# A change to a kernel

A Trainium2 kernel in raw Bass. Each change is traced through the code before it is run; then its result is given, and at the end why.

## The inputs

From the reference program:

~~~python
D_MODEL = 1024
BATCH = 1
SEQ = 512
DEPTH = 2
HEAD_DIM = 128
RET_HEADS = 4
MOBA_HEADS = 4
FOX_HEADS = 8
RET_WIDTH = RET_HEADS * HEAD_DIM
MOBA_WIDTH = MOBA_HEADS * HEAD_DIM
FOX_WIDTH = FOX_HEADS * HEAD_DIM
RET_CHUNK = 128
MOBA_BLOCK = 256
MOBA_TOPK = 3
MOBA_Q_CHUNK = 32
FOX_Q_BLOCK = 128
N_REL_BUCKETS = 32
REL_MAX_DISTANCE = 128
ROPE_BASE = 10000.0
RMS_EPS = 1e-6
GN_EPS = 1e-5
NEG = -1e30
FFN_HIDDEN = ((8 * D_MODEL + 3 * 256 - 1) // (3 * 256)) * 256
N_EVEN = (DEPTH + 1) // 2
N_ODD = DEPTH // 2
EVEN_IN = 4 * RET_WIDTH + 3 * MOBA_WIDTH
ODD_IN = 3 * FOX_WIDTH + FOX_HEADS
kernel_name = "hybrid_retention_moba_fox_block"
_drawn_inputs = setup_inputs
def setup_inputs(seed: int = 0) -> dict:
    key = jax.random.key(seed)
    ks = jax.random.split(key, 15)
    f32 = jnp.float32
    def w(k, shape, fan_in):
        return jax.random.normal(k, shape, f32) * (fan_in ** -0.5)
    def gain(k, shape):
        return 1.0 + 0.05 * jax.random.normal(k, shape, f32)
    return {
        "x": jax.random.normal(ks[0], (BATCH, SEQ, D_MODEL), f32),
        "rel_bias": 0.5 * jax.random.normal(ks[1], (N_REL_BUCKETS, MOBA_HEADS), f32),
        "norm_mix_pre": gain(ks[2], (DEPTH, D_MODEL)),
        "norm_mix_post": gain(ks[3], (DEPTH, D_MODEL)),
        "norm_ffn_pre": gain(ks[4], (DEPTH, D_MODEL)),
        "norm_ffn_post": gain(ks[5], (DEPTH, D_MODEL)),
        "even_w_in": w(ks[6], (N_EVEN, D_MODEL, EVEN_IN), D_MODEL),
        "even_gn": gain(ks[7], (N_EVEN, RET_WIDTH)),
        "even_w_out": w(ks[8], (N_EVEN, RET_WIDTH + MOBA_WIDTH, D_MODEL), RET_WIDTH + MOBA_WIDTH),
        "odd_w_in": w(ks[9], (N_ODD, D_MODEL, ODD_IN), D_MODEL),
        "odd_b_forget": 2.0 + 0.5 * jax.random.normal(ks[10], (N_ODD, FOX_HEADS), f32),
        "odd_w_out": w(ks[11], (N_ODD, FOX_WIDTH, D_MODEL), FOX_WIDTH),
        "ffn_w_in": w(ks[12], (DEPTH, D_MODEL, 2 * FFN_HIDDEN), D_MODEL),
        "ffn_w_out": w(ks[13], (DEPTH, FFN_HIDDEN, D_MODEL), FFN_HIDDEN),
    }
def setup_inputs(seed=0):
    import zlib
    import numpy as np
    out = dict(_drawn_inputs(seed))
    spreads = {}
    factors = {}
    for name, (base, spread) in spreads.items():
        noise = np.random.default_rng([zlib.crc32(name.encode()), seed]).standard_normal(out[name].shape)
        drawn = base * np.exp(spread * noise) if base else spread * noise
        out[name] = __import__('jax').numpy.asarray(drawn.astype(out[name].dtype))
    for name, factor in factors.items():
        out[name] = (out[name] * factor).astype(out[name].dtype)
    return out
~~~

## The kernel

This version passes the check below. Parts that the changes do not touch are left out, as marked.

~~~python
from contextlib import ExitStack
import numpy as np
import concourse.bass as bass
from concourse import mybir
F32 = mybir.dt.float32
F32R = mybir.dt.float32r
BF16 = mybir.dt.bfloat16
ALU = mybir.AluOpType
ACT = mybir.ActivationFunctionType
AX_X = mybir.AxisListType.X
P = 128
SEQ, DIM, HEAD = 512, 1024, 128
TILES = SEQ // P
KT = DIM // P
RET, MOBA, FOX = 4, 4, 8
# ... lines 16 to 22 left out
SCALE = HEAD ** -0.5
DIFFS = SEQ + P
WARM = (10, 3, 3)
QUERY_ORDER = (3, 0, 2, 1)
RING = 4
# ... lines 28 to 36 stand in the diff
GATE1 = QK1 + 2 * FOX
V1 = GATE1 + 1
OUT1 = V1 + 8
FIN1 = OUT1 + 8
FOUT1 = FIN1 + 2 * FT
N_CHUNKS = FOUT1 + FT
AFTER = [QK0, FIN0, QK1, FIN1, N_CHUNKS]
def build(nc, x_in, weights, norms, gn_gain, rel_bias, forget_bias, ident_in, mask_in, decay_in,
# ... lines 45 to 47 left out
    bias_rows = nc.dram_tensor("bias_rows", [MOBA, P, DIFFS], F32, kind="Internal")
    with ExitStack() as ctx:
        def sb(name, shape, dt=F32):
            return ctx.enter_context(nc.sbuf_tensor(name, shape, dt))
        def sem(name):
            return ctx.enter_context(nc.semaphore(name))
        arena_at = (nc.sbuf_base + 31) // 32 * 32
        sb("arena", [P, 90 * 256 + 8])
        def arena(name, shape, kib, dt=F32):
            return nc.alloc_sbuf_tensor_at(name, shape, dt, offset=arena_at + kib * 1024)
        ret_qk = arena("ret_qk", [P, 2 * RET, SEQ], 0)
        moba_qk = arena("moba_qk", [P, 2 * MOBA, SEQ], 16)
        ret_v = arena("ret_v", [P, TILES, RET * HEAD], 32)
        moba_v = arena("moba_v", [P, TILES, MOBA * HEAD], 40)
        ret_gate = arena("ret_gate", [P, TILES, RET * HEAD], 48)
        decay = arena("decay", [P, RET, SEQ], 56)
        rel = arena("rel", [P, MOBA, SEQ], 64)
        gn = arena("gn", [P, RET * HEAD], 72)
# ... lines 66 to 70 left out
        rel_table = arena("rel_table", [P, MOBA], 86)
# ... lines 72 to 75 left out
        select_r = arena("select_r", [P, FOX * P], 68, F32R)
        f_hi = arena("f_hi", [P, SEQ], 72, F32R)
        f_lo = arena("f_lo", [P, SEQ], 74, F32R)
        gate_work = arena("gate_work", [P, 5, SEQ], 78)
        prod_hi = arena("prod_hi", [P, FT, SEQ], 0, F32R)
# ... lines 81 to 94 stand in the diff
        masks = sb("masks", [P, 2 * P], BF16)
        sum_post, rstd_post = sb("sum_post", [P, 16]), sb("rstd_post", [P, 16])
        sum_pre, rstd_pre = sb("sum_pre", [P, 16]), sb("rstd_pre", [P, 16])
        minus_half = sb("minus_half", [P, 4])
        gn_mean, gn_sum, gn_rstd = (sb(n, [P, 4 * RET]) for n in ("gn_mean", "gn_sum", "gn_rstd"))
        units = TILES * (MOBA + FOX)
        minus_max, row_sum, row_rec = (sb(n, [P, units]) for n in ("minus_max", "row_sum", "row_rec"))
        forget_b = sb("forget_b", [P, 1])
        ps = ctx.enter_context(nc.psum_tensor("ps", [P, 8, SEQ], F32))
        raw_landed = [sem(f"raw_landed{i}") for i in range(RING)]
        hi_done, lo_done, chunk_used = sem("hi_done"), sem("lo_done"), sem("chunk_used")
        x_landed = [sem(f"x_landed{t}") for t in range(TILES)]
        ident_landed, tables_landed = sem("ident_landed"), sem("tables_landed")
        rel_in_landed, rotary_landed = sem("rel_in_landed"), sem("rotary_landed")
        gain_pre_landed, gain_post_landed = sem("gain_pre_landed"), sem("gain_post_landed")
        select_landed, select_ready = sem("select_landed"), sem("select_ready")
        y_done, post_summed, post_rstd, x_updated = (
            sem(n) for n in ("y_done", "post_summed", "post_rstd", "x_updated"))
        pre_summed, pre_rstd, normed, h_turned, h_hi_done, h_ready = (
# ... lines 114 to 119 stand in the diff
        forget_logit, forget_log, f_ready, f_spread = (
            sem(n) for n in ("forget_logit", "forget_log", "f_ready", "f_spread"))
        ret_scored, ret_decayed, ret_out, ret_centred, ret_summed, ret_rstd, ret_normed, ret_y = (
            sem(n) for n in ("ret_scored", "ret_decayed", "ret_out", "ret_centred", "ret_summed",
                             "ret_rstd", "ret_normed", "ret_y"))
        scored, logits, exped, probs, probs_turned, probs_t_ready = (
            sem(n) for n in ("scored", "logits", "exped", "probs", "probs_turned", "probs_t_ready"))
        head_done, head_hi, head_ready = sem("head_done"), sem("head_hi"), sem("head_ready")
        silu_done, product_done, product_hi, product_ready = (
            sem(n) for n in ("silu_done", "product_done", "product_hi", "product_ready"))
        vec_step, act_step, pool_step = sem("vec_step"), sem("act_step"), sem("pool_step")
        stored = sem("stored")
# ... lines 132 to 135 left out
        def _(sp):
# ... lines 137 to 148 left out
            with nc.sync.Fori(1, groups) as g:
                for i in range(RING):
                    sp.wait_ge(lo_done, g * RING + (i + 1 - RING))
                    sp.dma_start(w_raw[:, i], weights[g * RING + i]).then_inc(raw_landed[i], 16)
            for c in range(groups * RING, N_CHUNKS):
                sp.wait_ge(lo_done, c + 1 - RING)
# ... lines 155 to 160 left out
        def _(pool):
            steps = [0]
            def low(c, group=0):
                pool.wait_ge(hi_done, group * RING + (c + 1))
                nc.gpsimd.tensor_tensor(w_lo[:, c % RING], w_raw[:, c % RING],
                                        w_hi[:, c % RING].bitcast(F32), ALU.subtract).then_inc(lo_done, 1)
            def lows(c0, c1):
                n = (c1 - c0) // RING
                if n > 1:
                    with nc.gpsimd.Fori(0, n) as g:
                        for i in range(RING):
                            low(c0 + i, g)
                    c0 += n * RING
                for c in range(c0, c1):
                    low(c)
# ... lines 176 to 192 left out
            def boundary(b):
# ... lines 194 to 201 left out
                post_rstds(b, 3)
                if b < 4:
                    low(AFTER[b] + 2)
                pre_rstds(b, 3)
                if b < 4:
# ... lines 207 to 213 stand in the diff
                nc.gpsimd.tensor_tensor(ret_gate[:, t, :], ret_gate[:, t, :], gn[:], ALU.mult).then_inc(gate_scaled, 1)
            for h in range(RET):
                pool.wait_ge(ret_summed, TILES * (h + 1))
                rstd(gn_rstd[:, 4 * h:4 * h + 4], gn_sum[:, 4 * h:4 * h + 4], HEAD, GN_EPS, ret_rstd)
# ... lines 218 to 224 stand in the diff
                at = AFTER[b] + RING
            lows(at, N_CHUNKS)
            boundary(4)
        @block.scalar
        def _(act):
# ... lines 230 to 234 left out
            def high(c, group=0):
                if c >= RING:
                    act.wait_ge(chunk_used, group * RING + (c + 1 - RING))
                act.wait_ge(raw_landed[c % RING], group * 16 + 16 * (c // RING + 1))
                nc.scalar.activation(w_hi[:, c % RING], w_raw[:, c % RING], ACT.Copy).then_inc(hi_done, 1)
            def highs(c0, c1):
                n = (c1 - c0) // RING
                if n > 1:
                    with nc.scalar.Fori(0, n) as g:
                        for i in range(RING):
                            high(c0 + i, g)
                    c0 += n * RING
                for c in range(c0, c1):
                    high(c)
            def sum_post_squares(b, t):
# ... lines 250 to 252 left out
                else:
                    act.wait_ge(chunk_used, AFTER[b])
# ... lines 255 to 258 left out
                nc.scalar.activation(squares[:], ps[:, 2 * t:2 * t + 2, :], ACT.Square,
                                     accum_out=sum_post[:, q:q + 1]).then_inc(post_summed, 1)
            def sum_pre_squares(b, t):
# ... lines 262 to 268 left out
                elif t:
# ... lines 270 to 272 left out
            def turned_high(b, t):
                act.wait_ge(h_turned, 4 * b + t + 1)
                nc.scalar.activation(h_hi[:, :, cols(t)],
                                     ps[:, 2 * t:2 * t + 2, :].rearrange("p a (k s) -> p (a k) s", s=P),
                                     ACT.Copy).then_inc(h_hi_done, 1)
            def boundary(b):
# ... lines 279 to 286 left out
                if b == 0:
                    high(AFTER[b])
                if b < 4:
                    turned_high(b, 0)
                if 0 < b < 4:
                    high(AFTER[b])
                if b < 4:
                    if b:
                        high(AFTER[b] + 1)
                    turned_high(b, 1)
                    if b == 0:
                        high(AFTER[b] + 1)
                    high(AFTER[b] + 2)
                sums(2, False, True)
                if b < 4:
                    high(AFTER[b] + 3)
                sums(3, True, True)
# ... lines 304 to 310 stand in the diff
                    act.wait_ge(x_updated, 4 * b)
                    act.dma_start(gain_post[:], norms[b, 1].partition_broadcast(P)).then_inc(gain_post_landed, 16)
            def head_high(hd):
                act.wait_ge(head_done, hd + 1)
                nc.scalar.activation(h_hi[:, hd % KT, :], ps[:, 5 + 2 * (hd % 2), :], ACT.Copy).then_inc(head_hi, 1)
            def attention(heads, unit0, head0, also={}):
                n_units = TILES * heads
                for n in range(n_units + 7):
                    if n < n_units:
                        u, i = unit0 + n, QUERY_ORDER[n % TILES]
                        act.wait_ge(logits, u + 1)
                        nc.scalar.activation(work[:, n % 4, 0:(i + 1) * P], work[:, n % 4, 0:(i + 1) * P],
                                             ACT.Exp, bias=minus_max[:, u:u + 1], scale=-1.0,
                                             accum_out=row_sum[:, u:u + 1]).then_inc(exped, 1)
                    m = n - 3
                    if 0 <= m < n_units:
                        h, i, u = m // TILES, QUERY_ORDER[m % TILES], unit0 + m
                        act.wait_ge(probs_turned, u + 1)
                        if h >= 2:
                            act.wait_ge(head_done, head0 + h - 1)
                        elif unit0 == 0:
                            act.wait_ge(ret_out, RET - 1 + h)
                        nc.scalar.activation(probs_t[:, h % 2, 0:i + 1, cols(i)],
                                             ps[:, 4 + 2 * (u % 2), 0:(i + 1) * P].rearrange("p (j q) -> p j q", q=P),
                                             ACT.Copy).then_inc(probs_t_ready, 1)
                    m = n - 6
                    if m >= 0 and m % TILES == 3:
                        head_high(head0 + m // TILES)
                    if n in also:
                        also[n]()
            def ffn(c0, tile0):
                def pair(p, gate_bank, group=0, step=0):
                    at = group * step
                    high(c0 + RING + 2 * p, group if step else 0)
                    high(c0 + RING + 2 * p + 1, group if step else 0)
                    act.wait_ge(chunk_used, group * RING * bool(step) + (c0 + 2 * p + 2))
                    if tile0 + p >= 2:
                        act.wait_ge(product_done, at + (tile0 + p - 1))
                    nc.scalar.activation(work[:, p % 2, :], ps[:, gate_bank, :], ACT.Silu).then_inc(silu_done, 1)
                    act.wait_ge(product_done, at + (tile0 + p + 1))
                    nc.scalar.activation(prod_hi[:, at + p, :] if step else prod_hi[:, p, :],
                                         work[:, 2 + p % 2, :], ACT.Copy).then_inc(product_hi, 1)
                pair(0, 0)
                pair(1, 2)
                with nc.scalar.Fori(0, (FT - 2) // 2) as g:
                    pair(2, 1, g, 2)
                    pair(3, 5, g, 2)
# ... lines 358 to 364 stand in the diff
            act.dma_start(forget_b[0:FOX, :], forget_bias).then_inc(tables_landed, 16)
            highs(QK0 + RING, QK0 + 3 * RING)
            act.wait_ge(rel_copied, 1)
            act.dma_start(bias_rows.ap(), bias_row[0:MOBA, :].unsqueeze(1).to_broadcast([MOBA, P, DIFFS])).then_inc(rel_stored, 16)
# ... lines 369 to 378 stand in the diff
                    n = TILES * h + t
                    if n:
# ... lines 381 to 390 stand in the diff
            highs(FOUT0 + RING, QK1)
            boundary(2)
            act.dma_start(select[0:FOX, :], select_in).then_inc(select_landed, 16)
            highs(QK1 + RING, GATE1 + RING + 1)
            act.wait_ge(forget_logit, 1)
            own(nc.scalar.activation(gate_work[0:FOX, 3, :], gate_work[0:FOX, 2, :], ACT.Exp))
            nc.scalar.activation(gate_work[0:FOX, 2, :], gate_work[0:FOX, 3, :], ACT.Ln, bias=1.0).then_inc(forget_log, 1)
            highs(GATE1 + RING + 1, OUT1 + RING - 1)
            def copy_v(*tiles):
                for t in tiles:
                    if t < TILES - 1:
                        act.wait_ge(v_done, t + 1)
                    else:
                        act.wait_ge(chunk_used, OUT1)
                    nc.scalar.activation(fox_v[:, t, SEQ:2 * SEQ], ps[:, 4 + t, :], ACT.Copy).then_inc(fox_v_read, 1)
            attention(FOX, TILES * MOBA, KT, {2: lambda: copy_v(0, 2), 3: lambda: copy_v(1, 3), 4: lambda: high(OUT1 + RING - 1)})
            highs(OUT1 + RING, FIN1)
            boundary(3)
            ffn(FIN1, FT)
            highs(FOUT1 + RING, N_CHUNKS)
            boundary(4)
        @block.vector
        def _(vec):
            steps = [0]
            def own(ins):
                steps[0] += 1
                ins.then_inc(vec_step, 1)
                vec.wait_ge(vec_step, steps[0])
            def post(b, t):
                q = 4 * (b - 1) + t
                row = work[:, 2 * (t % 2):2 * (t % 2) + 2, :].rearrange("p a s -> p (a s)")
                vec.wait_ge(gain_post_landed, 16 * b)
                vec.wait_ge(post_rstd, q + 1)
                if t >= 2:
                    vec.wait_ge(x_updated, q - 1)
                    if b < 4:
                        vec.wait_ge(h_turned, 4 * b + t - 1)
# ... lines 428 to 431 left out
            def pre(b, t):
                q = 4 * b + t
                row = work[:, 2 * (t % 2):2 * (t % 2) + 2, :].rearrange("p a s -> p (a s)")
                vec.wait_ge(gain_pre_landed, 16 * (b + 1))
                vec.wait_ge(pre_rstd, q + 1)
                if b:
                    vec.wait_ge(x_updated, q - 3)
                elif t >= 2:
                    vec.wait_ge(h_turned, q - 1)
# ... lines 441 to 443 left out
            def turned_low(b, t):
                vec.wait_ge(h_hi_done, 4 * b + t + 1)
# ... lines 446 to 448 left out
            def boundary(b):
                if b in (2, 4):
                    vec.wait_ge(product_ready, FT * b // 2)
# ... lines 452 to 471 left out
            def evacuate(to, bank, scale=None):
                if scale is None:
                    ins = nc.vector.tensor_copy(to, ps[:, bank, :])
                else:
                    ins = nc.vector.tensor_scalar(to, ps[:, bank, :], scale, None, ALU.mult)
                ins.then_inc(evacuated, 1)
            def head_low(hd):
                vec.wait_ge(head_hi, hd + 1)
                nc.vector.tensor_tensor(h_lo[:, hd % KT, :], ps[:, 5 + 2 * (hd % 2), :],
                                        h_hi[:, hd % KT, :].bitcast(F32), ALU.subtract).then_inc(head_ready, 1)
            def attention(heads, unit0, head0, table, also={}):
                n_units = TILES * heads
                for n in range(n_units + 8):
                    if n < n_units:
                        u, h, i = unit0 + n, n // TILES, QUERY_ORDER[n % TILES]
                        vec.wait_ge(scored, u + 1)
                        if n >= 4:
                            vec.wait_ge(probs_turned, u - 3)
                        nc.vector.tensor_tensor_reduce(
                            work[:, n % 4, 0:(i + 1) * P], ps[:, u % 4, 0:(i + 1) * P], table(h, i),
                            -1.0, float(np.finfo(np.float32).max), ALU.add, ALU.min,
                            minus_max[:, u:u + 1]).then_inc(logits, 1)
                    m = n - 1
                    if 0 <= m < n_units:
                        u, i = unit0 + m, QUERY_ORDER[m % TILES]
                        vec.wait_ge(exped, u + 1)
                        own(nc.vector.reciprocal(row_rec[:, u:u + 1], row_sum[:, u:u + 1]))
                        nc.vector.tensor_scalar(work[:, m % 4, 0:(i + 1) * P], work[:, m % 4, 0:(i + 1) * P],
                                                row_rec[:, u:u + 1], None, ALU.mult).then_inc(probs, 1)
                    m = n - 7
                    if m >= 0 and m % TILES == 3:
                        head_low(head0 + m // TILES)
                    if n in also:
                        also[n]()
            def ffn(c0, tile0):
                def pair(p, up_bank, group=0, step=0):
                    at = group * step
                    vec.wait_ge(silu_done, at + (tile0 + p + 1))
                    if tile0 + p >= 2:
                        vec.wait_ge(product_ready, at + (tile0 + p - 1))
                    nc.vector.tensor_tensor(work[:, 2 + p % 2, :], work[:, p % 2, :], ps[:, up_bank, :],
                                            ALU.mult).then_inc(product_done, 1)
                    vec.wait_ge(product_hi, at + (tile0 + p + 1))
                    tile = at + p if step else p
# ... lines 516 to 523 left out
            vec.wait_ge(rotary_landed, 16)
            for i in range(2 * RET):
                vec.wait_ge(chunk_used, QK0 + i + 1)
                to, bank = ret_qk[:, i, :], ps[:, i % 4, :]
                nc.vector.tensor_tensor(to, bank, rotary[:, 0, :], ALU.mult).then_inc(turned_parts, 1)
                if i:
                    vec.wait_ge(evacuated, i)
                nc.vector.tensor_tensor(turned[0:64, :], ps[64:128, i % 4, :], rotary[64:128, 1, :],
                                        ALU.mult).then_inc(turned_parts, 1)
                nc.vector.tensor_tensor(turned[64:128, :], ps[0:64, i % 4, :], rotary[0:64, 1, :],
                                        ALU.mult).then_inc(turned_parts, 1)
                vec.wait_ge(turned_parts, 3 * (i + 1))
                nc.vector.tensor_tensor(to, to, turned[:], ALU.add).then_inc(evacuated, 1)
                if i == RING:
                    vec.wait_ge(rel_rows_done, 2)
                    nc.vector.tensor_copy(bias_row[0:MOBA, :].rearrange("h (a s) -> h a s", a=2),
                                          ps[0:MOBA, 6:8, 0:DIFFS // 2]).then_inc(rel_copied, 1)
# ... lines 541 to 552 stand in the diff
                for j in range(TILES):
                    vec.wait_ge(ret_scored, 4 * h + j + 1)
                    if h >= 2:
                        vec.wait_ge(ret_out, h - 1)
                    nc.vector.tensor_tensor(probs_t[:, h % 2, j, 0:SEQ - j * P], ps[:, j, 0:SEQ - j * P],
# ... lines 558 to 560 left out
            def centre(h):
                bank, mean = by_tile(ps[:, 4 + 2 * (h % 2), :]), gn_mean[:, 4 * h:4 * h + 4]
                vec.wait_ge(ret_out, h + 1)
                own(nc.vector.tensor_reduce(mean, bank, AX_X, ALU.add))
                own(nc.vector.tensor_scalar(mean, mean, 1.0 / HEAD, None, ALU.mult))
                nc.vector.tensor_tensor(by_tile(ret_y_rows[:, h, :]), bank, mean.unsqueeze(2).to_broadcast([P, TILES, HEAD]),
                                        ALU.subtract).then_inc(ret_centred, 1)
            def norm(h):
                y = by_tile(ret_y_rows[:, h, :])
                vec.wait_ge(ret_rstd, h + 1)
                vec.wait_ge(ret_centred, h + 1)
                nc.vector.tensor_tensor(
                    y, y, gn_rstd[:, 4 * h:4 * h + 4].unsqueeze(2).to_broadcast([P, TILES, HEAD]),
                    ALU.mult).then_inc(ret_normed, 1)
            for h in range(RET):
                decays(h)
                if h:
                    centre(h - 1)
# ... lines 579 to 590 stand in the diff
                        vec.wait_ge(chunk_used, g * 4 + (QK1 + i + 1))
                        evacuate(fox_qk[:, g * 4 + i, :], i, scale)
            vec.wait_ge(select_landed, 16)
            nc.vector.tensor_copy(select_r[0:FOX, :], select[0:FOX, :]).then_inc(select_ready, 1)
            z, low, neg, one, total = (gate_work[0:FOX, n, :] for n in range(5))
            vec.wait_ge(chunk_used, GATE1 + 1)
            own(nc.vector.tensor_scalar(z, ps[0:FOX, 4, :], forget_b[0:FOX, :], None, ALU.add))
# ... lines 598 to 600 left out
            vec.wait_ge(forget_log, 1)
# ... lines 602 to 606 left out
            vec.wait_ge(chunk_used, V1 + 4)
            for t in range(TILES):
                evacuate(fox_v[:, t, 0:SEQ], t)
            for h in range(FOX):
                vec.wait_ge(f_spread, h + 1)
                evacuate(minus_f[:, h, :], h % TILES)
            attention(FOX, TILES * MOBA, KT, lambda h, i: minus_f[:, h, 0:(i + 1) * P])
# ... lines 614 to 617 left out
        def _(pe):
# ... lines 619 to 623 left out
            def column_chunk(c, bank, at=slice(0, SEQ)):
                for k in range(KT):
                    last = exact(ps[:, bank, at], [w[:, c % RING, cols(k)] for w in (w_hi, w_lo)],
                                 [h[:, k, at] for h in (h_hi, h_lo)], k == 0, k == KT - 1)
                return last
            def row_chunk(c, k0, n_k, banks, tiles=range(TILES), source=(h_hi, h_lo), done=None):
                for kk in range(2):
                    k = k0 + kk
                    for t in tiles:
                        last = exact(ps[:, banks[t], :], [s[:, k, cols(t)] for s in source],
                                     [w[:, c % RING, kk * SEQ:(kk + 1) * SEQ] for w in (w_hi, w_lo)],
                                     k == 0, k == n_k - 1)
                        if done is not None and k == n_k - 1 and t < TILES - 1:
                            last.then_inc(done, 1)
                return last
            def turn(b, t):
                pe.wait_ge(normed, 4 * b + t + 1)
                for k in range(KT):
                    last = nc.tensor.transpose(ps[:, 2 * t + k // 4, cols(k % 4)],
                                               work[:, 2 * (t % 2) + k // 4, cols(k % 4)], ident[:])
                last.then_inc(h_turned, 1)
            def first_columns(b):
                c0 = AFTER[b]
                pe.wait_ge(h_ready, 4 * b + 2)
                for i in range(RING):
# ... lines 649 to 651 left out
                    pe.wait_ge(lo_done, c0 + i + 1)
                    column_chunk(c0 + i, i, slice(0, SEQ // 2))
                pe.wait_ge(h_ready, 4 * b + 4)
                for i in range(RING):
                    column_chunk(c0 + i, i, slice(SEQ // 2, SEQ)).then_inc(chunk_used, 1)
            def rows(c0, n, n_k, banks, source=(h_hi, h_lo), ready=None, k0=0):
                for i in range(n):
                    if ready is not None:
                        ready(k0 + 2 * i + 1)
                    pe.wait_ge(lo_done, c0 + i + 1)
                    row_chunk(c0 + i, k0 + 2 * i, n_k, banks, source=source).then_inc(chunk_used, 1)
            def last_rows(b, k0, n_k, banks, source=(h_hi, h_lo)):
                c0 = AFTER[b] - RING
                for t in range(TILES):
                    for i in range(RING):
                        if t == 0:
                            pe.wait_ge(lo_done, c0 + i + 1)
                        if b < 4 and t == TILES - 1 and i in (0, 2):
                            turn(b, i // 2)
                        last = row_chunk(c0 + i, k0 + 2 * i, n_k, banks, (t,), source)
                        if t == TILES - 1:
                            last.then_inc(chunk_used, 1)
                        elif i == RING - 1:
                            last.then_inc(y_done, 1)
            halves = [[2 * t + half for t in range(TILES)] for half in range(2)]
            def filler(heads, unit0, c0):
                def tile(t):
                    if t == 0:
                        pe.wait_ge(logits, unit0 + TILES * heads)
                        pe.wait_ge(lo_done, c0 + 1)
                    row_chunk(c0, 0, KT, halves[0], (t,))
                last = TILES * heads
                return {last + 1: lambda: tile(0), last + 2: lambda: tile(1)}
            def project_out(b, c0, head0):
                def ready(k):
                    pe.wait_ge(head_ready, head0 + k + 1)
                row_chunk(c0, 0, KT, halves[0], (2, 3)).then_inc(chunk_used, 1)
                rows(c0 + 1, 3, KT, halves[0], ready=ready, k0=2)
                last_rows(b, 0, KT, halves[1])
            def ffn(b, c_in, c_out, tile0):
                first_columns(b)
                with nc.tensor.Fori(0, (2 * FT - RING) // RING) as g:
                    for i in range(RING):
                        p = (RING + i) // 2
                        pe.wait_ge(product_done, g * 2 + (tile0 + p - 1 + i % 2))
                        pe.wait_ge(lo_done, g * RING + (c_in + RING + i + 1))
                        column_chunk((c_in + i) % RING, 2 * i + 1).then_inc(chunk_used, 1)
# ... lines 699 to 704 left out
            def attention(heads, unit0, head0, q, k, v, masked, also={}, part=None):
                n_units = TILES * heads
                for n in range(n_units + 6 if part != 0 else TILES):
                    if n < n_units and (n >= TILES or part != 1):
# ... lines 709 to 711 left out
                        elif masked:
                            pe.wait_ge(evacuated, first + 2 * FOX + TILES + TILES + n + 1)
                        else:
                            pe.wait_ge(ret_decayed, 4 * (RET - 1) + n + 1)
                        last = mm(ps[:, u % 4, 0:(i + 1) * P], q[:, h, cols(i)], k[:, h, 0:(i + 1) * P],
                                  start=True, stop=True)
                        if masked:
                            last = mm(ps[:, u % 4, cols(i)], masks[:, 0:P], masks[:, P:2 * P],
                                      start=False, stop=True, skip_group_check=True)
                        last.then_inc(scored, 1)
# ... lines 722 to 724 left out
                    if 0 <= m < n_units:
# ... lines 726 to 731 left out
                        else:
                            pe.wait_ge(ret_centred, RET - 1 + u)
                        for j in range(i + 1):
                            last = nc.tensor.transpose(ps[:, 4 + 2 * (u % 2), cols(j)],
                                                       work[:, m % 4, cols(j)], ident[:])
                        last.then_inc(probs_turned, 1)
                    m = n - 5
                    if m >= 0 and m % TILES == 3:
# ... lines 740 to 743 left out
                        if hd == KT:
                            pe.wait_ge(fox_v_read, TILES)
                        for j in range(TILES):
                            last = mm(ps[:, 5 + 2 * (hd % 2), j * P:SEQ], v[:, j, h * HEAD:(h + 1) * HEAD],
                                      probs_t[:, h % 2, j, j * P:SEQ], start=j == 0, stop=j == TILES - 1)
                        last.then_inc(head_done, 1)
# ... lines 750 to 752 left out
            def warm(n):
                for _ in range(n):
                    mm(ps[:, 7, 0:P], ident[:], ident[:], start=True, stop=True)
# ... lines 756 to 762 left out
            for half in range(2):
                mm(ps[0:MOBA, 6 + half, 0:DIFFS // 2], rel_table[0:BUCKETS + 1, :],
                   onehot[0:BUCKETS + 1, half * (DIFFS // 2):(half + 1) * (DIFFS // 2)],
                   start=True, stop=True).then_inc(rel_rows_done, 1)
            with nc.tensor.Fori(1, (RV0 - QK0) // RING) as g:
                for i in range(RING):
                    pe.wait_ge(evacuated, g * RING + (i + 1 - RING))
                    pe.wait_ge(lo_done, g * RING + (QK0 + i + 1))
                    column_chunk(i, i).then_inc(chunk_used, 1)
# ... lines 772 to 785 stand in the diff
                pe.wait_ge(ret_decayed, 4 * h + 4)
                if h >= 2:
                    pe.wait_ge(ret_centred, h - 1)
                for i in range(TILES):
                    for j in range(i + 1):
                        last = mm(ps[:, 4 + 2 * (h % 2), cols(i)], probs_t[:, h % 2, j, cols(i - j)],
                                  ret_v[:, j, h * HEAD:(h + 1) * HEAD], start=j == 0, stop=j == i)
                last.then_inc(ret_out, 1)
            def ret_turn(h):
# ... lines 795 to 820 stand in the diff
                    pe.wait_ge(evacuated, g * RING + (first + i + 1 - RING))
                    pe.wait_ge(lo_done, g * RING + (QK1 + i + 1))
                    column_chunk((QK1 + i) % RING, i).then_inc(chunk_used, 1)
            pe.wait_ge(lo_done, GATE1 + 1)
            column_chunk(GATE1, 4).then_inc(chunk_used, 1)
            pe.wait_ge(evacuated, first + 2 * FOX)
            rows(V1, 4, KT, [0, 1, 2, 3])
            pe.wait_ge(f_ready, 1)
            pe.wait_ge(select_ready, 1)
            def spread(h):
                pe.wait_ge(evacuated, first + 2 * FOX + h + 1)
                mm(ps[:, h % TILES, :], select_r[0:FOX, cols(h)], f_hi[0:FOX, :], start=True, stop=False)
                mm(ps[:, h % TILES, :], select_r[0:FOX, cols(h)], f_lo[0:FOX, :],
                   start=False, stop=True).then_inc(f_spread, 1)
            def fox(part):
                attention(FOX, TILES * MOBA, KT, fox_qk[:, 0:FOX], fox_qk[:, FOX:2 * FOX], fox_v, True,
                          filler(FOX, TILES * MOBA, OUT1), part)
            for i in range(3):
                rows(V1 + 4 + i, 1, KT, [4, 5, 6, 7], k0=2 * i)
# ... lines 840 to 842 left out
            pe.wait_ge(lo_done, V1 + 8)
            row_chunk(V1 + 7, 6, KT, [4, 5, 6, 7], done=v_done).then_inc(chunk_used, 1)
            fox(1)
            project_out(3, OUT1, KT)
            ffn(3, FIN1, FOUT1, FT)
def constants():
# ... lines 849 to 852 left out
    log_g = np.log1p(-(2.0 ** (-5.0 - np.arange(RET))))
# ... lines 854 to 869 left out
def column_chunks(w):
    n = w.shape[1] // P
    return w.reshape(KT, P, n, P).transpose(2, 1, 0, 3).reshape(n, P, KT * P)
def row_chunks(w):
    k, n = w.shape[0] // (2 * P), w.shape[1] // SEQ
    return w.reshape(k, 2, P, n, SEQ).transpose(3, 0, 2, 1, 4).reshape(n * k, P, 2 * SEQ)
def ffn_chunks(w_in, w_out):
    both = np.stack([column_chunks(w_in[:, :HIDDEN]), column_chunks(w_in[:, HIDDEN:])], axis=1)
    return [both.reshape(2 * FT, P, CHUNK), row_chunks(w_out)]
def kernel(x, rel_bias, norm_mix_pre, norm_mix_post, norm_ffn_pre, norm_ffn_post, even_w_in, even_gn,
           even_w_out, odd_w_in, odd_b_forget, odd_w_out, ffn_w_in, ffn_w_out):
    import concourse.bacc as bacc
    from concourse.bass_utils import run_bass_kernel_spmd
    import ml_dtypes
    a = np.asarray
    even, odd = a(even_w_in)[0], a(odd_w_in)[0]
    ffn_in, ffn_out = a(ffn_w_in), a(ffn_w_out)
    rw, mw, fw = RET * HEAD, MOBA * HEAD, FOX * HEAD
# ... lines 888 to 895 stand in the diff
        *ffn_chunks(ffn_in[1], ffn_out[1]),
    ])
    assert stream.shape == (N_CHUNKS, P, CHUNK)
    pre = [a(norm_mix_pre)[0], a(norm_ffn_pre)[0], a(norm_mix_pre)[1], a(norm_ffn_pre)[1]]
    post = [a(norm_mix_post)[0], a(norm_ffn_post)[0], a(norm_mix_post)[1], a(norm_ffn_post)[1]]
    ident, mask, decay, rotary, onehot, select = constants()
    arrays = {
        "x_in": a(x)[0],
        "weights": stream,
        "norms": np.stack([np.stack(pre), np.stack(post)], axis=1),
        "gn_gain": a(even_gn)[0],
        "rel_bias": np.concatenate([a(rel_bias), np.ones((1, MOBA), np.float32)]),
# ... lines 908 to 923 left out
~~~

## The check

Each version is built for the chip and then run in the instruction-level simulator with its race detector on. The run must end, and the outputs must be finite and agree with the reference within bounds. A version can fail by a data race, a semaphore race, a deadlock, NaN or inf, wrong values, a read of memory that it has not written, or a refusal by the build. The simulator fills memory that was never written with NaN and refuses most reads of bytes that still belong to an earlier tile.

## Change 1, to the kernel above

~~~diff
--- before.py
+++ after.py
@@ -28,9 +28,9 @@
 CHUNK = 1024
 QK0 = 0
 RV0 = QK0 + 2 * (RET + MOBA)
-MV0 = RV0 + 4
-RG0 = MV0 + 4
-OUT0 = RG0 + 4
+RG0 = RV0 + 4
+MV0 = RG0 + 4
+OUT0 = MV0 + 4
 FIN0 = OUT0 + 8
 FOUT0 = FIN0 + 2 * FT
 QK1 = FOUT0 + FT
@@ -81,14 +81,14 @@
         prod_lo = arena("prod_lo", [P, FT, SEQ], 44, F32R)
         x = sb("x", [P, TILES, DIM])
         h_hi = sb("h_hi", [P, KT, SEQ], F32R)
-        h_lo_at = (nc.sbuf_base + 31) // 32 * 32
         h_lo = sb("h_lo", [P, KT, SEQ], F32R)
-        ret_y_rows = nc.alloc_sbuf_tensor_at("ret_y_rows", [P, RET, SEQ], F32, offset=h_lo_at + RET * SEQ * 4)
         w_raw = sb("w_raw", [P, RING, CHUNK])
         w_hi = sb("w_hi", [P, RING, CHUNK], F32R)
         w_lo = sb("w_lo", [P, RING, CHUNK], F32R)
+        gains_at = (nc.sbuf_base + 31) // 32 * 32
         gain_post = sb("gain_post", [P, DIM])
         gain_pre = sb("gain_pre", [P, DIM])
+        ret_y_rows = nc.alloc_sbuf_tensor_at("ret_y_rows", [P, RET, SEQ], F32, offset=gains_at)
         work = sb("work", [P, 4, SEQ])
         squares = sb("squares", [P, DIM], BF16)
         ident = sb("ident", [P, P])
@@ -114,6 +114,7 @@
             sem(n) for n in ("pre_summed", "pre_rstd", "normed", "h_turned", "h_hi_done", "h_ready"))
         evacuated, turned_parts = sem("evacuated"), sem("turned_parts")
         gate_done, gate_scaled = sem("gate_done"), sem("gate_scaled")
+        moba_v_done, moba_v_read = sem("moba_v_done"), sem("moba_v_read")
         v_done, fox_v_read = sem("v_done"), sem("fox_v_read")
         rel_rows_done, rel_copied, rel_stored, rel_landed = (
             sem(n) for n in ("rel_rows_done", "rel_copied", "rel_stored", "rel_landed"))
@@ -207,7 +208,7 @@
                     low(AFTER[b] + 3)
             own(nc.gpsimd.memset(minus_half[:], -0.5))
             boundary(0)
-            lows(RING, OUT0 + RING)
+            lows(RING, OUT0)
             pool.wait_ge(tables_landed, 16 * 4)
             for t in range(TILES):
                 pool.wait_ge(gate_done, t + 1)
@@ -218,7 +219,7 @@
                 y = ret_y_rows[:, h, :].rearrange("p (t d) -> p t d", d=HEAD)
                 pool.wait_ge(ret_normed, h + 1)
                 nc.gpsimd.tensor_tensor(y, y, ret_gate[:, :, h * HEAD:(h + 1) * HEAD], ALU.mult).then_inc(ret_y, 1)
-            at = OUT0 + RING
+            at = OUT0
             for b in range(1, 4):
                 lows(at, AFTER[b])
                 boundary(b)
@@ -304,7 +305,7 @@
                 if b < 4:
                     turned_high(b, 2)
                     turned_high(b, 3)
-                if b < 3:
+                if 0 < b < 3:
                     act.wait_ge(normed, 4 * b + 4)
                     act.dma_start(gain_pre[:], norms[b + 1, 0].partition_broadcast(P)).then_inc(gain_pre_landed, 16)
                 if 0 < b < 4:
@@ -358,7 +359,6 @@
             act.dma_start(ident[:], ident_in).then_inc(ident_landed, 16)
             act.dma_start(gain_pre[:], norms[0, 0].partition_broadcast(P)).then_inc(gain_pre_landed, 16)
             boundary(0)
-            act.dma_start(gain_post[:], norms[0, 1].partition_broadcast(P)).then_inc(gain_post_landed, 16)
             act.dma_start(decay[:], decay_in).then_inc(tables_landed, 16)
             act.dma_start(gn[:], gn_gain.partition_broadcast(P)).then_inc(tables_landed, 16)
             act.dma_start(masks[:], mask_in).then_inc(tables_landed, 16)
@@ -369,10 +369,10 @@
             highs(QK0 + 3 * RING, RV0 + RING)
             act.wait_ge(rel_stored, 16)
             act.dma_start(rel[:], bass.AP(bias_rows, P - 1, [[DIFFS - 1, P], [P * DIFFS, MOBA], [1, SEQ]])).then_inc(rel_landed, 16)
-            highs(RV0 + RING, OUT0 + RING)
-            act.wait_ge(chunk_used, OUT0)
+            highs(RV0 + RING, OUT0)
+            act.wait_ge(chunk_used, MV0)
             for t in range(TILES):
-                nc.scalar.activation(ret_gate[:, t, :], ps[:, 4 + t, :], ACT.Silu).then_inc(gate_done, 1)
+                nc.scalar.activation(ret_gate[:, t, :], ps[:, t, :], ACT.Silu).then_inc(gate_done, 1)
             def squares_of(h):
                 act.wait_ge(ret_centred, h + 1)
                 for t in range(TILES):
@@ -381,10 +381,29 @@
                         act.wait_ge(ret_summed, n)
                     nc.scalar.activation(squares[:, 0:P], ret_y_rows[:, h, cols(t)], ACT.Square,
                                          accum_out=gn_sum[:, n:n + 1]).then_inc(ret_summed, 1)
-            for h in range(RET - 1):
-                squares_of(h)
-            attention(MOBA, 0, RET, {1: lambda: head_high(0), 2: lambda: squares_of(3), 3: lambda: head_high(1),
-                                     5: lambda: head_high(2), 7: lambda: head_high(3)})
+            def copy_moba_v(t):
+                if t < TILES - 1:
+                    act.wait_ge(moba_v_done, t + 1)
+                else:
+                    act.wait_ge(chunk_used, OUT0)
+                nc.scalar.activation(moba_v[:, t, :], ps[:, 5 + 2 * (t % 2), :], ACT.Copy).then_inc(moba_v_read, 1)
+            copy_moba_v(0)
+            squares_of(0)
+            squares_of(1)
+            copy_moba_v(1)
+            squares_of(2)
+            def last_squares():
+                squares_of(3)
+                copy_moba_v(3)
+            def load_gains():
+                act.wait_ge(head_done, RET)
+                act.dma_start(gain_post[:], norms[0, 1].partition_broadcast(P)).then_inc(gain_post_landed, 16)
+                act.dma_start(gain_pre[:], norms[1, 0].partition_broadcast(P)).then_inc(gain_pre_landed, 16)
+            attention(MOBA, 0, RET, {
+                1: lambda: copy_moba_v(2), 2: last_squares, 4: lambda: head_high(0),
+                5: lambda: head_high(1), 6: lambda: head_high(2), 7: lambda: head_high(3),
+                8: lambda: high(OUT0), 9: lambda: high(OUT0 + 1), 10: lambda: high(OUT0 + 2),
+                11: lambda: high(OUT0 + 3), 12: load_gains})
             highs(OUT0 + RING, FIN0)
             boundary(1)
             ffn(FIN0, 0)
@@ -541,12 +560,9 @@
             for i in range(2 * MOBA):
                 vec.wait_ge(chunk_used, QK0 + 2 * RET + i + 1)
                 evacuate(moba_qk[:, i, :], i % 4, SCALE if i < MOBA else None)
-            vec.wait_ge(chunk_used, MV0)
+            vec.wait_ge(chunk_used, RG0)
             for t in range(TILES):
                 evacuate(ret_v[:, t, :], 4 + t)
-            vec.wait_ge(chunk_used, RG0)
-            for t in range(TILES):
-                evacuate(moba_v[:, t, :], t)
             vec.wait_ge(tables_landed, 16 * 4)
             vec.wait_ge(rel_landed, 16)
             def decays(h):
@@ -579,12 +595,12 @@
                 if h >= 2:
                     norm(h - 2)
             attention(MOBA, 0, RET, lambda h, i: rel[:, h, (TILES - 1 - i) * P:SEQ],
-                      {0: lambda: norm(2), 1: lambda: centre(3), 2: lambda: head_low(0),
-                       3: lambda: head_low(1), 4: lambda: norm(3), 6: lambda: head_low(2), 7: lambda: head_low(3)})
+                      {0: lambda: norm(2), 1: lambda: centre(3), 3: lambda: norm(3), 4: lambda: head_low(0),
+                       5: lambda: head_low(1), 6: lambda: head_low(2), 7: lambda: head_low(3)})
             boundary(1)
             ffn(FIN0, 0)
             boundary(2)
-            first = 2 * (RET + MOBA) + 2 * TILES
+            first = 2 * (RET + MOBA) + TILES
             for scale, g0 in ((SCALE, 0), (None, FOX // 4)):
                 with nc.vector.Fori(g0, g0 + FOX // 4) as g:
                     for i in range(4):
@@ -772,14 +788,25 @@
             pe.wait_ge(rel_copied, 1)
             rows(RV0, 4, KT, [4, 5, 6, 7])
             pe.wait_ge(evacuated, RV0)
-            rows(MV0, 4, KT, [0, 1, 2, 3])
+            rows(RG0, 4, KT, [0, 1, 2, 3])
             pe.wait_ge(evacuated, RV0 + TILES)
-            rows(RG0, 4, KT, [4, 5, 6, 7])
-            pe.wait_ge(evacuated, RV0 + 2 * TILES)
+            def moba_values(t):
+                if t >= 2:
+                    pe.wait_ge(moba_v_read, t - 1)
+                for i in range(RING):
+                    if t == 0:
+                        pe.wait_ge(lo_done, MV0 + i + 1)
+                    last = row_chunk(MV0 + i, 2 * i, KT, [5 + 2 * (t % 2)] * TILES, (t,))
+                    if t == TILES - 1:
+                        last.then_inc(chunk_used, 1)
+                    elif i == RING - 1:
+                        last.then_inc(moba_v_done, 1)
             def ret_scores(h):
                 for j in range(TILES):
                     if h >= 1:
                         pe.wait_ge(ret_decayed, 4 * (h - 1) + j + 1)
+                    else:
+                        pe.wait_ge(gate_done, j + 1)
                     mm(ps[:, j, 0:SEQ - j * P], ret_qk[:, RET + h, cols(j)], ret_qk[:, h, j * P:SEQ],
                        start=True, stop=True).then_inc(ret_scored, 1)
             def ret_output(h):
@@ -795,26 +822,30 @@
                 pe.wait_ge(ret_y, h + 1)
                 if h >= 2:
                     pe.wait_ge(head_ready, h - 1)
+                else:
+                    pe.wait_ge(moba_v_read, h + 3)
                 for t in range(TILES):
                     last = nc.tensor.transpose(ps[:, 5 + 2 * (h % 2), cols(t)], ret_y_rows[:, h, cols(t)], ident[:])
                 last.then_inc(head_done, 1)
+            moba_values(0)
             ret_scores(0)
             ret_scores(1)
-            pe.wait_ge(gate_done, TILES)
             ret_output(0)
             ret_scores(2)
             ret_output(1)
+            moba_values(1)
             ret_scores(3)
             ret_output(2)
             def last_output():
-                ret_turn(0)
+                moba_values(2)
                 ret_output(3)
             attention(MOBA, 0, RET, moba_qk[:, 0:MOBA], moba_qk[:, MOBA:2 * MOBA], moba_v, False,
-                      {1: last_output, 2: lambda: ret_turn(1), 4: lambda: ret_turn(2), 6: lambda: ret_turn(3),
+                      {1: last_output, 2: lambda: moba_values(3), 3: lambda: ret_turn(0),
+                       4: lambda: ret_turn(1), 5: lambda: ret_turn(2), 6: lambda: ret_turn(3),
                        **filler(MOBA, 0, OUT0)})
             project_out(1, OUT0, 0)
             ffn(1, FIN0, FOUT0, 0)
-            first = 2 * (RET + MOBA) + 2 * TILES
+            first = 2 * (RET + MOBA) + TILES
             first_columns(2)
             with nc.tensor.Fori(1, 2 * FOX // RING) as g:
                 for i in range(RING):
@@ -888,8 +919,8 @@
     q_and_k = np.concatenate([even[:, :2 * rw], even[:, 4 * rw:4 * rw + 2 * mw]], axis=1)
     gate = np.concatenate([odd[:, 3 * fw:], np.zeros((DIM, P - FOX), np.float32)], axis=1)
     stream = np.concatenate([
-        column_chunks(q_and_k), row_chunks(even[:, 2 * rw:3 * rw]), row_chunks(even[:, 4 * rw + 2 * mw:]),
-        row_chunks(even[:, 3 * rw:4 * rw]), row_chunks(a(even_w_out)[0]),
+        column_chunks(q_and_k), row_chunks(even[:, 2 * rw:3 * rw]), row_chunks(even[:, 3 * rw:4 * rw]),
+        row_chunks(even[:, 4 * rw + 2 * mw:]), row_chunks(a(even_w_out)[0]),
         *ffn_chunks(ffn_in[0], ffn_out[0]),
         column_chunks(odd[:, :2 * fw]), column_chunks(gate), row_chunks(odd[:, 2 * fw:3 * fw]),
         row_chunks(a(odd_w_out)[0]),
~~~

### Trace

**Step 1. Hunks, in order.**
- Chunk constants: RV0=16, RG0=20, MV0=24, OUT0=28; FIN0 stays 36.
- `ret_y_rows` moves from the upper half of `h_lo` to `gains_at`.
- New semaphores `moba_v_done` and `moba_v_read`.
- Pool: `lows` stops at OUT0 and resumes there after the retention loop.
- ACT boundary(0) no longer reloads `gain_pre`, and the early `gain_post` DMA goes.
- ACT: gate Silu reads banks 0-3; `copy_moba_v`, `load_gains` and OUT0 highs appear; the `also` table is rearranged.
- DVE: `moba_v` evacuations go, `also` is rearranged, `first` = 20.
- PE: gate rows use banks 0-3; `moba_values(t)` uses banks 5 and 7; waits in `ret_scores` and `ret_turn` change.
- Host: stream order.

**Step 2. Stream and counts.** The host now gives q/k, ret v (`2*rw:3*rw`), gate (`3*rw:4*rw`), moba v, which matches RV0, RG0, MV0. `evacuated` reaches 16 after q/k and 20 after ret v. With no `moba_v` evacuations, `first = 2*(RET+MOBA)+TILES` = 20 on both engines. DVE reads ret v at `chunk_used` ≥ RG0 = 20, which is right.

**Step 3. Space under `ret_y_rows`.** It needs 4·512·4 = 8192 bytes; `gain_post` plus `gain_pre` are 4096+4096. `gains_at` rounds the base just as the old `h_lo_at` did. Do gains and rows overlap in time? The first `gain_pre` is read by `pre(0,t)`. `centre(0)` waits on `ret_out`, which lies behind PE work that needed `normed` and `h_ready`, so those reads are over. `gain_post` is not loaded until `load_gains`.

**Step 4. Can `load_gains` overwrite live rows?** It waits `head_done` ≥ 4. PE issues `ret_turn(0..3)` at n=3,4,5,6, and the first attention head increments at n=8 (m=3), so value 4 means `ret_turn(3)` finished; the Trainium skill's tensor-engine page says matmuls complete in program order. `ret_turn(3)` waited `ret_y` 4, behind Pool's product, DVE's `norm(3)` and ACT's `squares_of(3)`. Every user of the rows is ordered. `gain_pre_landed` goes 16 to 32 and `gain_post_landed` to 16, the values boundary(1) waits for.

**Step 5. Removed wait in ACT boundary(0).** `act.wait_ge(normed, 4)` went with its DMA. `turned_high(0,3)` still waits `h_turned` 4, and that implies `normed` 4.

**Step 6. Gate on banks 0-3.** PE waits `evacuated` 16 before `rows(RG0,...)`, so moba q/k have left these banks. ACT waits `chunk_used` ≥ 24, all gate chunks. `ret_scores(0)` writes bank j after `gate_done` j+1; Silu of bank j+1 may run then, in another bank. `ret_scores(1)` waits `ret_decayed`, later than that. Removing the `gate_done` wait before `ret_output(0)` exposes bank 4, but its last content was ret v, covered by `evacuated` 20.

**Step 7. `moba_values` banks.** t=0 bank 5, t=1 bank 7: both clear by `evacuated` 20. t=2 bank 5 waits `moba_v_read` 1; t=3 bank 7 waits 2. `ret_turn(0)` bank 5 waits 3, `ret_turn(1)` bank 7 waits 4, `ret_turn(2)` and (3) wait `head_ready` 1 and 2. `ret_output` uses banks 4 and 6. Each four-chunk accumulation is issued without another group in its bank; start is at k=0 and stop at k=7.

**Step 8. Weight ring held.** `chunk_used` stays 24 until `moba_values(3)`, then goes 25 to 28. `high(27)` needs 24, so all four MV chunks load. `high(28)` waits 25 and runs at ACT n=8; PE's t=3 is at n=2. Is the last copy early? `copy_moba_v(3)` waits 28, reached only by the last increment. Pool's `low(28)` comes after `y(3)`; the filler needs `lo_done` 29 at PE n=17.

**Step 9. `h_hi` and `h_lo` reuse.** The values matmuls read all eight k slots until PE n=2. `head_high(0)` waits `head_done` 1, from `ret_turn(0)` at n=3, so no slot is replaced early; `head_low(0)` waits `head_hi`.

**Step 10. Who orders `moba_v` for PE?** ACT writes it into fp32 SBUF from PSUM, legal for that engine. PE first reads it at n=8; `ret_turn(1)` at n=4 already waited `moba_v_read` 4.

**Step 11. Cycle before attention?** PE: values(0), scores 0,1, output 0, scores 2, output 1, values(1), scores 3, output 2. ACT: copy 0, squares 0,1, copy 1, squares 2. Squares 1 needs `centre(1)`, which needs output 1, before values(1). Copy 1 needs values(1). DVE's `norm(0)` needs squares 0 only; `norm(1)` follows `centre(2)` and needs squares 1. No cycle.

**Step 12. Cycle inside attention?**
- DVE n=0 `norm(2)` needs squares 2, issued before ACT's attention. PE n=1 values(2) needs read 1, output 3 needs centred 2.
- ACT n=1 copy 2 needs values(2). DVE n=1 `centre(3)` needs output 3.
- PE n=2 values(3) needs read 2. ACT n=2 squares 3 needs `centre(3)`; copy 3 needs PE n=2. DVE n=3 `norm(3)` needs squares 3.
- PE n=3 turn 0 needs read 3 and `ret_y` 1. PE n=4 turn 1 needs read 4. ACT and DVE n=4 handle head 0, after PE n=3.
- PE n=5 needs `head_ready` 1 (n=4); PE n=6 needs 2 (n=5) and `ret_y` 4 (from n=3). Heads 2 and 3 follow at n=6 and 7.
- PE n=17 filler reads heads 0 and 1, already ordered by turn 3's `head_ready` 2.

The offset of PE's probability transposes and the head-output waits are left out; the diff does not alter those lines, and head order stays 0 to 3.

**Step 13. Weighing.** No place stayed open. The riskiest new access is the gain DMA over `ret_y_rows`; `act.wait_ge(head_done, RET)` closes it. Next is the held weight ring, which releases before ACT asks for it. The version should pass, with residual doubt from left-out lines.

Verdict before the run: it passes the check (chance of passing: 87 in 100).

### Result

The version passed the check.

## Why change 1 passed

A near version failed with a data race:

~~~text
RaceCondition: Single-core race (core 0)
READ(h_lo) without proper synchronization with prior op WRITE(ret_y_rows_73) which is DVE instruction #64, but this READ is only synchronized with DVE instructions through #61.
Prior Instruction I-1578 : DVE TensorTensor wait:S[vec_step]>=2 out=[dt.float32@ret_y_rows_73_set:[[2048, 128], [1, 512]]] in=[dt.float32@ps_set+2048:[[4096, 128], [1, 512]], dt.float32@gn_mean_set:[[16, 128], [1, 4], [0, 128]]] op=AluOpType.subtract  update:S[ret_centred]++1
[cut]
~~~

From that version to this one:

~~~diff
--- before.py
+++ after.py
@@ -82,12 +82,12 @@
         x = sb("x", [P, TILES, DIM])
         h_hi = sb("h_hi", [P, KT, SEQ], F32R)
-        h_lo_at = (nc.sbuf_base + 31) // 32 * 32
         h_lo = sb("h_lo", [P, KT, SEQ], F32R)
-        ret_y_rows = nc.alloc_sbuf_tensor_at("ret_y_rows", [P, RET, SEQ], F32, offset=h_lo_at + RET * SEQ * 4)
         w_raw = sb("w_raw", [P, RING, CHUNK])
         w_hi = sb("w_hi", [P, RING, CHUNK], F32R)
         w_lo = sb("w_lo", [P, RING, CHUNK], F32R)
+        gains_at = (nc.sbuf_base + 31) // 32 * 32
         gain_post = sb("gain_post", [P, DIM])
         gain_pre = sb("gain_pre", [P, DIM])
+        ret_y_rows = nc.alloc_sbuf_tensor_at("ret_y_rows", [P, RET, SEQ], F32, offset=gains_at)
         work = sb("work", [P, 4, SEQ])
         squares = sb("squares", [P, DIM], BF16)
@@ -306,5 +306,5 @@
                     turned_high(b, 2)
                     turned_high(b, 3)
-                if b < 3:
+                if 0 < b < 3:
                     act.wait_ge(normed, 4 * b + 4)
                     act.dma_start(gain_pre[:], norms[b + 1, 0].partition_broadcast(P)).then_inc(gain_pre_landed, 16)
@@ -360,5 +360,4 @@
             act.dma_start(gain_pre[:], norms[0, 0].partition_broadcast(P)).then_inc(gain_pre_landed, 16)
             boundary(0)
-            act.dma_start(gain_post[:], norms[0, 1].partition_broadcast(P)).then_inc(gain_post_landed, 16)
             act.dma_start(decay[:], decay_in).then_inc(tables_landed, 16)
             act.dma_start(gn[:], gn_gain.partition_broadcast(P)).then_inc(tables_landed, 16)
@@ -397,9 +396,13 @@
                 squares_of(3)
                 copy_moba_v(3)
+            def load_gains():
+                act.wait_ge(head_done, RET)
+                act.dma_start(gain_post[:], norms[0, 1].partition_broadcast(P)).then_inc(gain_post_landed, 16)
+                act.dma_start(gain_pre[:], norms[1, 0].partition_broadcast(P)).then_inc(gain_pre_landed, 16)
             attention(MOBA, 0, RET, {
                 1: lambda: copy_moba_v(2), 2: last_squares, 4: lambda: head_high(0),
                 5: lambda: head_high(1), 6: lambda: head_high(2), 7: lambda: head_high(3),
                 8: lambda: high(OUT0), 9: lambda: high(OUT0 + 1), 10: lambda: high(OUT0 + 2),
-                11: lambda: high(OUT0 + 3)})
+                11: lambda: high(OUT0 + 3), 12: load_gains})
             highs(OUT0 + RING, FIN0)
             boundary(1)
~~~

The fragile point is that `moba_values` now reads all eight k slots of `h_lo` after retention output has begun. The near version placed `ret_y_rows` at `h_lo_at + RET * SEQ * 4`, 8192 bytes in, so head 0's rows were slot 4 of `h_lo`.

The message names a DVE subtract that reads `ps_set+2048` (bank 4) and writes `ret_y_rows` head 0: `centre(0)`. The cut message does not show the reader; likely it is `moba_values(1)`. Before it, `ret_scores(2)` and `ret_output(1)` wait for `ret_decayed` up to 8, the end of `decays(1)`. `centre(0)` is the next three DVE instructions, which fits a write at #64 and synchronization through #61.

Here `offset=gains_at` puts the rows over `gain_post` and `gain_pre`, 4096 bytes each, which no values matmul reads. The gain loads move too: `if 0 < b < 3` drops the early reload, and `load_gains` waits `head_done` ≥ 4, after `ret_turn(3)` has read the last rows.

In the kernel before the change, the V and gate rows stood before `ret_output(0)` in PE order, and `centre` waits `ret_out`, so `h_lo` was finished first. The rule, that overlapping accesses need an ordering, is the message's; the overlap is the code's.

On a chip. No chip run of this version is shown, and a pass in the simulator leaves that open.

The trace in hindsight. The forecast was right. Steps 3 and 4 carried the new alias: 8192 bytes over the two gains, freed by `head_done` 4. Step 1 noted the move out of `h_lo`, but step 9, on the `h_lo` reads until PE n=2, never tied them to it: the hazard that the near version hit is closed in the code and went unnamed. Step 12 rested in part on left-out lines for the transposes' offset and the head-output waits; the pass settles in the simulator that no deadlock follows there. It settles likewise the held ring of step 8.

To carry over. When a change moves reads of a buffer later, list every tensor allocated by offset over that buffer and check that each of its writers still comes after the last moved read; when such an alias is moved, repeat the check on its new home.
